# A change to a kernel

A Trainium2 kernel in raw Bass for eight cores. Each change is traced through the code before it is run; then its result is given, and at the end why.

## The inputs

From the reference program:

~~~python
D_MODEL = 1024
BATCH = 32
SEQ = 2048
DEPTH = 1
HEAD_DIM = 64
N_HEADS = D_MODEL // HEAD_DIM
N_HEADS_NA = N_HEADS // 2
N_HEADS_DIL = N_HEADS - N_HEADS_NA
GRID_W = 64
NA_ROWS_MAX = 8
NA_COLS = 16
DIL_PAIRS = ((128, 1), (512, 4), (2048, 16))
ROPE_THETA = 10000.0
N_GROUPS = 4
EXPERTS_PER_GROUP = 8
N_EXPERTS = N_GROUPS * EXPERTS_PER_GROUP
TOP_K_IN_GROUP = 2
D_EXPERT = 512
PLE_DIM = 256
EPS = 1e-6
NEG = -1e30
kernel_name = "hybrid_na_dilated_hiermoe_encoder"
def setup_inputs(seed: int = 0) -> dict:
    key = jax.random.key(seed)
    ks = jax.random.split(key, 23)
    f32 = jnp.float32
    D = D_MODEL
    na_w = N_HEADS_NA * HEAD_DIM
    dil_w = N_HEADS_DIL * HEAD_DIM
    def nrm(k, shape, sc):
        return sc * jax.random.normal(k, shape, f32)
    def gain(k, shape):
        return 1.0 + 0.05 * jax.random.normal(k, shape, f32)
    return {
        "x": nrm(ks[0], (BATCH, SEQ, D), 1.0),
        "p": nrm(ks[1], (DEPTH, BATCH, SEQ, PLE_DIM), 1.0),
        "g_attn": gain(ks[2], (DEPTH, D)),
        "w_qkv": nrm(ks[3], (DEPTH, D, 3 * D), D ** -0.5),
        "q_norm_na": gain(ks[4], (DEPTH, HEAD_DIM)),
        "k_norm_na": gain(ks[5], (DEPTH, HEAD_DIM)),
        "rpb_na": nrm(ks[6], (DEPTH, N_HEADS_NA, 2 * NA_ROWS_MAX - 1, 2 * NA_COLS - 1), 0.5),
        "q_norm_dil": gain(ks[7], (DEPTH, HEAD_DIM)),
        "k_norm_dil": gain(ks[8], (DEPTH, HEAD_DIM)),
        "g_out_na": gain(ks[9], (DEPTH, na_w)),
        "g_out_dil": gain(ks[10], (DEPTH, dil_w)),
        "w_o": nrm(ks[11], (DEPTH, D, D), D ** -0.5),
        "g_ffn": gain(ks[12], (DEPTH, D)),
        "w_router_group": nrm(ks[13], (DEPTH, D, N_GROUPS), D ** -0.5),
        "b_router_group": nrm(ks[14], (DEPTH, N_GROUPS), 0.01),
        "w_router_expert": nrm(ks[15], (DEPTH, N_GROUPS, D, EXPERTS_PER_GROUP), D ** -0.5),
        "b_router_expert": nrm(ks[16], (DEPTH, N_GROUPS, EXPERTS_PER_GROUP), 0.01),
        "w_exp_gate": nrm(ks[17], (DEPTH, N_EXPERTS, D, D_EXPERT), D ** -0.5),
        "w_exp_up": nrm(ks[18], (DEPTH, N_EXPERTS, D, D_EXPERT), D ** -0.5),
        "w_exp_down": nrm(ks[19], (DEPTH, N_EXPERTS, D_EXPERT, D), D_EXPERT ** -0.5),
        "g_ple": gain(ks[20], (DEPTH, D)),
        "w_ple_gate": nrm(ks[21], (DEPTH, D, D), D ** -0.5),
        "w_ple_proj": nrm(ks[22], (DEPTH, PLE_DIM, D), PLE_DIM ** -0.5),
    }
~~~

## The kernel

This version passes the check below. Parts that the changes do not touch are left out, as marked.

~~~python
import contextlib
import heapq
import numpy as np
import concourse.bass as bass
import concourse.mybir as mybir
from concourse.bass_utils import run_bass_kernel_spmd
F32 = mybir.dt.float32
BF16 = mybir.dt.bfloat16
U8 = mybir.dt.uint8
I32 = mybir.dt.int32
ALU = mybir.AluOpType
AF = mybir.ActivationFunctionType
AX = mybir.AxisListType
S = 2048
D = 1024
NCH = 16
NCORES = 8
EPS = 1e-6
SEM_EPOCH = 12000
class Buf:
    __slots__ = ("name", "last_w", "readers", "excl")
    def __init__(self, name="", excl=False):
        self.name = name
        self.last_w = None
        self.readers = []
        self.excl = excl
class Inst:
    __slots__ = ("eng", "fn", "deps", "is_dma", "dsem", "need_inc", "sem", "val", "odeps", "cost")
    def __init__(self, eng, fn, is_dma, dsem):
        self.eng = eng
        self.fn = fn
        self.deps = []
        self.is_dma = is_dma
        self.dsem = dsem
        self.need_inc = False
        self.sem = None
        self.val = None
        self.odeps = []
        self.cost = None
class DmaSem:
    def __init__(self, name, group=False, free=False):
        self.name = name
        self.free = free
        self.group = group
        self.count = 0
        self.handle = None
class Prog:
    ENGS = ("pe", "act", "dve", "pool", "sp")
    def __init__(self, nc):
        self.nc = nc
        self.E = {"pe": nc.tensor, "act": nc.scalar, "dve": nc.vector, "pool": nc.gpsimd, "sp": nc.sync}
        self.insts = []
        self.dsems = []
        self.last = {}
        self.dmas_since = []
        self.bar_deps = []
        self.bar_pending = set()
    def dma_sem(self, name, group=False, free=False):
        s = DmaSem(name, group, free)
        self.dsems.append(s)
        return s
    def barrier(self):
        carry = list(self.bar_deps) if self.bar_pending else []
        self.bar_deps = list(self.last.values()) + list(self.dmas_since) + carry
        self.bar_pending = set(self.ENGS)
        self.dmas_since = []
    def op(self, eng, fn, reads=(), writes=(), dsem=None, indep=False, extra=()):
        ins = Inst(eng, fn, dsem is not None, dsem)
        deps = {}
        xr = [b for b in reads if b.excl]
# ... lines 71 to 76 left out
        for b in reads_d:
            if b.last_w is not None:
                deps[id(b.last_w)] = b.last_w
        for b in writes_d:
            if b.last_w is not None:
                deps[id(b.last_w)] = b.last_w
            for r in b.readers:
                deps[id(r)] = r
        if eng in self.bar_pending:
            self.bar_pending.discard(eng)
            for d in self.bar_deps:
                if d.is_dma or d.eng != eng:
                    deps[id(d)] = d
        for d in extra:
            deps[id(d)] = d
        for d in deps.values():
            if d is ins:
                continue
            ins.odeps.append(d)
            if d.eng == "pe" and eng == "pe" and not d.is_dma and dsem is None:
                continue
            ins.deps.append(d)
            d.need_inc = True
        for b in reads:
            b.readers.append(ins)
        for b in writes:
            b.last_w = ins
            b.readers = []
        self.insts.append(ins)
        if ins.is_dma:
            if not dsem.free:
                self.dmas_since.append(ins)
        else:
            self.last[eng] = ins
        return ins
    def reorder(self, i0):
        seg = self.insts[i0:]
        n = len(seg)
        pos = {id(x): i for i, x in enumerate(seg)}
        succ = [[] for _ in range(n)]
        npred = [0] * n
        first, lastd = {}, {}
        for i, x in enumerate(seg):
            pre = {pos[id(d)] for d in x.odeps if id(d) in pos}
            if x.eng in first:
                pre.add(first[x.eng])
            else:
                first[x.eng] = i
            if x.is_dma:
                if id(x.dsem) in lastd:
                    pre.add(lastd[id(x.dsem)])
                lastd[id(x.dsem)] = i
            for p in pre:
                succ[p].append(i)
            npred[i] = len(pre)
        base = {"pe": (0.25, 0.0), "act": (0.4, 0.0), "dve": (0.4, 0.0), "pool": (0.4, 0.0), "sp": (0.35, 0.0)}
        free = {k: 0.0 for k in self.ENGS}
        fut = {k: [] for k in self.ENGS}
        rdy = {k: [] for k in self.ENGS}
        avail = [0.0] * n
        for i in range(n):
            if npred[i] == 0:
                heapq.heappush(fut[seg[i].eng], (0.0, i))
        out = []
        while len(out) < n:
            best = None
            for k in self.ENGS:
                t = free[k]
                while fut[k] and fut[k][0][0] <= t:
                    heapq.heappush(rdy[k], heapq.heappop(fut[k])[1])
                if rdy[k]:
                    s = t
                elif fut[k]:
                    s = fut[k][0][0]
                else:
                    continue
                if best is None or s < best[0]:
                    best = (s, k)
            s, k = best
            while fut[k] and fut[k][0][0] <= s:
                heapq.heappush(rdy[k], heapq.heappop(fut[k])[1])
            i = heapq.heappop(rdy[k])
            x = seg[i]
            if x.is_dma:
                c = 0.35 if k == "sp" else 1.0
                done = s + c + (x.cost or 4.0)
            else:
                c = x.cost or base[k][0]
                done = s + c
            free[k] = s + c
            out.append((s, i))
            for j in succ[i]:
                y = seg[j]
                r = done + (0.06 if y.eng == k and not x.is_dma else 0.22)
                if y.eng == k and not x.is_dma and k == "pe":
                    r = done
                if avail[j] < r:
                    avail[j] = r
                npred[j] -= 1
                if npred[j] == 0:
                    heapq.heappush(fut[y.eng], (avail[j], j))
        self.est = max(free.values())
        self.insts[i0:] = [seg[i] for _, i in out]
        for x in self.insts[i0:]:
            if not x.is_dma:
                self.last[x.eng] = x
    def emit(self, stack, final_wait=()):
        nc = self.nc
        ecount = {k: 0 for k in self.E}
        eepoch = {k: 0 for k in self.E}
        for ins in self.insts:
            if ins.is_dma:
                ins.dsem.count += 16
                ins.sem = ins.dsem
                ins.val = ins.dsem.count
            elif ins.need_inc:
                if ecount[ins.eng] >= SEM_EPOCH:
                    ecount[ins.eng] = 0
                    eepoch[ins.eng] += 1
# ... lines 196 to 199 left out
        for k in self.E:
            for ep in range(eepoch[k] + 1):
                handles[(k, ep)] = stack.enter_context(nc.semaphore(f"s_{k}_{ep}"))
        for s in self.dsems:
            s.handle = stack.enter_context(nc.semaphore(f"d_{s.name}"))
        self.nsem = len(handles) + len(self.dsems)
        waited = {k: {} for k in self.E}
        nwait = 0
        for ins in self.insts:
            e = self.E[ins.eng]
            need = {}
            for d in ins.deps:
                key = d.sem
                val = d.sem.count if (d.is_dma and d.sem.group) else d.val
                if need.get(key, 0) < val:
                    need[key] = val
            w = waited[ins.eng]
            for key, val in need.items():
                if w.get(key, 0) >= val:
                    continue
                w[key] = val
# ... lines 221 to 223 left out
            bi = ins.fn(e)
            if ins.is_dma:
                bi.then_inc(ins.dsem.handle, 16)
            elif ins.need_inc:
                bi.then_inc(handles[ins.sem], 1)
# ... lines 229 to 231 left out
class Arena:
    def __init__(self, nc, stack, nbytes):
        self.t = stack.enter_context(nc.sbuf_tensor("arena", [128, nbytes], U8))
        self.n = nbytes
        self.top = 0
        self.peak = 0
    def alloc(self, shape, dtype):
        isz = 2 if dtype == BF16 else 4
        n = int(np.prod(shape))
        size = (n * isz + 63) // 64 * 64
        off = self.top
        self.last_off = off
        self.top += size
        self.peak = max(self.peak, self.top)
        assert self.top <= self.n, f"SBUF arena overflow {self.top} > {self.n}"
        ap = self.t[:, off:off + n * isz].bitcast(dtype)
        if len(shape) == 2:
            ap = ap.rearrange("p (a b) -> p a b", a=shape[0])
        elif len(shape) == 3:
            ap = ap.rearrange("p (a b c) -> p a b c", a=shape[0], b=shape[1])
        return ap
def _rope_tables():
    half = 32
    inv = np.float32(10000.0) ** (-(np.arange(half, dtype=np.float32) / np.float32(half)))
    ang = np.arange(S, dtype=np.float32)[:, None] * inv[None, :].astype(np.float32)
    return np.cos(ang).astype(np.float32), np.sin(ang).astype(np.float32)
def _na_structure():
# ... lines 259 to 266 left out
    for dl in range(-3, 4):
        tiles.append(np.tile(colm, (2, 2)).astype(np.float32))
        tdelta.append(dl + 3)
    lists = []
    for qc in range(16):
        lst = []
        for kc in range(16):
            dl = kc - qc
            vm = np.zeros((128, 128), bool)
            for kr in range(2):
                for qr in range(2):
                    r2 = 2 * kc + kr
                    r = 2 * qc + qr
                    if row_start[r] <= r2 < row_start[r] + 8:
                        vm[kr * 64:(kr + 1) * 64, qr * 64:(qr + 1) * 64] = colm
            if not vm.any():
                continue
            assert abs(dl) <= 3
# ... lines 285 to 297 left out
def _na_bias_gather_index():
    p = np.arange(128)
    f = np.arange(128)
    kr = (p // 64)[:, None, None]
    kcol = (p % 64)[:, None, None]
    qr = (f // 64)[None, None, :]
    c = (f % 64)[None, None, :]
    dl = (np.arange(7) - 3)[None, :, None]
    ri = np.clip(2 * dl + kr - qr + 7, 0, 14) + 0 * c
    ci = np.clip(kcol - c + 15, 0, 30) + 0 * dl
    return ri.astype(np.int64), ci.astype(np.int64)
_NA_TILES, _NA_TDELTA, _NA_LISTS = _na_structure()
NT_NA = _NA_TILES.shape[1]
def _runs(ids):
    out = []
    s = 0
    for i in range(1, len(ids) + 1):
        if i == len(ids) or ids[i] != ids[i - 1] + 1:
            out.append((s, i - s))
            s = i
    return out
NE_X = 32
NT_MAX = 256
NWB = 5
QEND = 0.88
def build_program(nseq=4):
    nc = bass.Bass("TRN2", target_bir_lowering=False)
    def din(name, shape):
        return nc.dram_tensor(name, list(shape), F32, kind="ExternalInput").ap()
# ... lines 327 to 332 left out
    biasG = din("biasG", [8, 128, 7 * 128])
# ... lines 334 to 351 left out
    out = nc.dram_tensor("out", [nseq, S, D], F32, kind="ExternalOutput").ap()
    NTOK = nseq * S
    NCK = NTOK // 128
    CAP = NTOK
    RPE = CAP // 128
    NT = 2 * NTOK // 128 + NE_X
    dXM = nc.dram_tensor("dXM", [NTOK, D], F32).ap()
    dH = nc.dram_tensor("dH", [NTOK, D], BF16).ap()
    dPerm = nc.dram_tensor("dPerm", [NE_X * CAP, 2], I32).ap()
    dW = [nc.dram_tensor(f"dW{i}", [NE_X, 128, 2048], BF16).ap() for i in range(6)]
    dY = nc.dram_tensor("dY", [NT * 128, D], F32).ap()
    dHT = nc.dram_tensor("dHT", [NCH, 128, D], BF16).ap()
    dV = nc.dram_tensor("dV", [NCH, 128, 384], BF16).ap()
    dWq = nc.dram_tensor("dWq", [4, 128, 6144], BF16).ap()
    dWo = nc.dram_tensor("dWo", [2, 128, 4096], BF16).ap()
    dEB = nc.dram_tensor("dEB", [8, 128, NT_NA * 128], BF16).ap()
    dRp = nc.dram_tensor("dRp", [NCH, 128, 256], F32).ap()
    dTbl = nc.dram_tensor("dTbl", [2 * 128, 4], I32).ap()
    P = Prog(nc)
    stack = contextlib.ExitStack()
    ARN = 212736
    ar = Arena(nc, stack, ARN)
    AR0 = nc.sbuf_base - ARN
    ps = [stack.enter_context(nc.psum_tensor(f"ps{i}", [128, 512], F32))[:, :] for i in range(8)]
    bPS = [Buf(f"ps{i}", excl=True) for i in range(8)]
    def op(eng, fn, r=(), w=(), dsem=None, indep=False, extra=(), cost=None):
        x = P.op(eng, fn, r, w, dsem, indep, extra)
        x.cost = cost
        return x
    def fe(a):
        return int(np.prod(a.shape[1:]))
    def mm(o, lhsT, rhs, st, sp, r, w):
        c = max(0.06, fe(rhs) / 1950.0) * (4.0 if rhs.dtype == F32 else 1.0)
        op("pe", lambda e: e.matmul(o, lhsT=lhsT, rhs=rhs, start=st, stop=sp), r, w, cost=c)
    def tr(o, i, idn, r, w):
        op("pe", lambda e: e.transpose(o, i, idn), r, w, cost=0.3 if i.dtype == F32 else 0.07)
    def act(o, i, func, r, w, **kw):
        c = 0.17 + 0.00085 * fe(i) + (0.2 if "accum_out" in kw else 0.0)
        op("act", lambda e: e.activation(out=o, in_=i, func=func, **kw), r, w, cost=c)
    def tt(eng, o, a, b, opx, r, w):
        n = fe(o)
        if eng == "pool":
            c = 0.45 + 0.15 * n
        elif a.dtype == F32 or o.dtype == F32:
            c = 0.14 + 0.00107 * n
        else:
            c = 0.11 + 0.00062 * n
        op(eng, lambda e: e.tensor_tensor(out=o, in0=a, in1=b, op=opx), r, w, cost=c)
    def ts(eng, o, a, s1, s2, op0, op1, r, w):
        c = 0.25 if eng == "pool" else 0.12 + 0.00062 * fe(o)
        if s2 is None:
            op(eng, lambda e: e.tensor_scalar(out=o, in0=a, scalar1=s1, scalar2=None, op0=op0), r, w, cost=c)
        else:
            op(eng, lambda e: e.tensor_scalar(out=o, in0=a, scalar1=s1, scalar2=s2, op0=op0, op1=op1), r, w, cost=c)
    def stt(o, a, sc, b, op0, op1, r, w):
        op("dve", lambda e: e.scalar_tensor_tensor(out=o, in0=a, scalar=sc, in1=b, op0=op0, op1=op1), r, w,
           cost=0.2 + 0.00107 * fe(o))
    def cp(eng, o, i, r, w):
        if eng == "act":
            op("act", lambda e: e.copy(out=o, in_=i), r, w, cost=0.17 + 0.00083 * fe(o))
        else:
            op(eng, lambda e: e.tensor_copy(out=o, in_=i), r, w, cost=0.14 + 0.00107 * fe(o))
    def red(o, i, opx, r, w):
        op("dve", lambda e: e.tensor_reduce(out=o, in_=i, axis=AX.X, op=opx), r, w, cost=0.14 + 0.00106 * fe(i))
    def recip(o, i, r, w):
        op("dve", lambda e: e.reciprocal(out=o, in_=i), r, w, cost=0.15 + 0.0068 * fe(o))
    def dma(eng, o, i, r, w, dsem, indep=False):
        return op(eng, lambda e: e.dma_start(out=o, in_=i), r, w, dsem, indep)
    def gather(o, src_ap, idx, r, w, dsem):
        op("pool", lambda e: e.indirect_dma_start(out=o, out_offset=None, in_=src_ap,
                                                  in_offset=bass.IndirectOffsetOnAxis(ap=idx, axis=0)), r, w, dsem)
    def scatter(dst_ap, i, idx, r, w, dsem):
        op("pool", lambda e: e.indirect_dma_start(out=dst_ap, out_offset=bass.IndirectOffsetOnAxis(ap=idx, axis=0),
                                                  in_=i, in_offset=None), r, w, dsem)
    ident_f = ar.alloc([128], F32)
    ident_b = ar.alloc([128], BF16)
# ... lines 428 to 436 left out
    run = ar.alloc([5, NE_X], F32)
    persist_top = ar.top
    Wr = ar.alloc([8, 36], F32)
    brow = ar.alloc([36], F32)
# ... lines 441 to 445 left out
    QKT = [ar.alloc([4, S], BF16) for _ in range(2)]
    VT = [ar.alloc([NCH, 384], BF16) for _ in range(2)]
# ... lines 448 to 450 left out
    EB = [ar.alloc([NT_NA, 128], BF16) for _ in range(2)]
# ... lines 452 to 458 left out
    XT = [ar.alloc([D], F32) for _ in range(3)]
    htmp = [ar.alloc([D], F32) for _ in range(2)]
    junk = ar.alloc([D], BF16)
    col = [ar.alloc([4], F32) for _ in range(6)]
    setup_top = ar.top
    V23 = [ar.alloc([NCH, 384], BF16) for _ in range(2)]
    OT = [ar.alloc([4, S], BF16) for _ in range(2)]
    mainA_top = ar.top
    ar.top = setup_top
    hTf = ar.alloc([8, 128], F32)
    Lg = ar.alloc([4, 36], F32)
# ... lines 470 to 472 left out
    rk = [ar.alloc([4, NE_X], F32) for _ in range(2)]
    ar.top = mainA_top
    bC, bTri, bC2 = Buf("consts"), Buf("tri"), Buf("consts2")
    bWp, bWo = Buf("wp"), Buf("wo")
# ... lines 477 to 481 left out
    bPm = [Buf() for _ in range(6)]
    bEB = [Buf(), Buf()]
    bNf, bQb, bRp, bS8, bRb, bHt = ([Buf(), Buf()] for _ in range(6))
    bBt, bSqT, bHTf, bJ, bL, bRt = (Buf() for _ in range(6))
    bXT = [Buf() for _ in range(3)]
# ... lines 487 to 497 left out
    bDWo = [Buf(), Buf()]
    bDEB = [Buf() for _ in range(8)]
    bDRp = Buf()
    CONST = [bC, bC2]
    sC = P.dma_sem("const", group=True)
    sSc = P.dma_sem("scat", group=True, free=True)
    sCast = P.dma_sem("wcast", group=True, free=True)
    sPz = P.dma_sem("permz")
    sWp = P.dma_sem("wple", group=True, free=True)
    sG3 = P.dma_sem("g3")
    sWp_ = P.dma_sem("wp")
    sWo_ = P.dma_sem("wo")
    sHl = [P.dma_sem(f"hl{i}") for i in range(3)]
    sHs = [P.dma_sem(f"hs{i}") for i in range(3)]
    sVs = [P.dma_sem(f"vs{i}") for i in range(2)]
    sV23 = [P.dma_sem(f"v23{i}") for i in range(2)]
    sEBl = [P.dma_sem(f"ebl{i}") for i in range(2)]
    sRp = [P.dma_sem(f"rp{i}") for i in range(2)]
    sXl_ = [P.dma_sem(f"xa{i}") for i in range(3)]
    sXs = [P.dma_sem(f"xs{i}") for i in range(3)]
    sDh = [P.dma_sem(f"dh{i}") for i in range(2)]
    sSet = [P.dma_sem(f"set{i}") for i in range(4)]
    finals = []
    dma("sp", ident_f, c_ident[:, :], [], [bC], sC, True)
    dma("sp", cidx, c_idx[:, 0:2], [], [bC], sC, True)
    dma("sp", crow, c_row[0:1, :].to_broadcast([128, 264]), [], [bC], sC, True)
    dma("sp", Wr, c_wr.rearrange("p (k j) -> p k j", j=36), [], [bC], sC, True)
    dma("sp", brow, c_vec[0:1, 2048:2084].to_broadcast([128, 36]), [], [bC], sC, True)
    dma("sp", gain_na, c_vec[0:1, 0:512].to_broadcast([128, 512]), [], [bC], sC, True)
    dma("sp", g_ffn_bc, g_ffn[0:1, :].to_broadcast([128, D]), [], [bC], sC, True)
    dma("pool", tri, c_tri[:, :], [], [bTri], P.dma_sem("tri"))
    dma("pool", Mx, c_mx[:, :], [], [bTri], P.dma_sem("mx"))
    op("pool", lambda e: e.memset(ones_b, 1.0), [], [bC2])
    op("pool", lambda e: e.memset(mhalf, -0.5), [], [bC2])
    op("pool", lambda e: e.memset(epsc, EPS), [], [bC2])
    cp("dve", ident_b, ident_f, [bC], [bC2])
    ts("dve", gain_na[:, 0:256], gain_na[:, 0:256], 0.125, None, ALU.mult, None, [bC], [bC2])
    ts("dve", run[:, 0, :], crow[:, 0:32], float(CAP), None, ALU.mult, None, [bC], [bRun])
    for i in range(2):
        for z in (64, 256):
            op("pool", lambda e, i=i, z=z: e.memset(VT[i][:, :, z:z + 64], 1.0), [], bV[i])
    ncast = [0]
    def cast_part():
        n = ncast[0]
        if n >= 6 * NE_X:
            return
        ncast[0] += 1
        e, m = n // 6, n % 6
        src = (w_eg, w_eu, w_ed)[m // 2][e, :, 2048 * (m % 2):2048 * (m % 2) + 2048]
        dma("pool", dW[m][e], src, [], [bDW], sCast, True)
    def rsqrt(v, n, b, scale=1.0):
        act(v, v, AF.Ln, [b] + CONST, [b], scale=scale, bias=epsc)
        act(v, v, AF.Exp, [b], [b], scale=-0.5)
    stmp = {}
    def setup_steps():
        st = []
        ar.top = setup_top
        wf = [ar.alloc([4, 768], F32) for _ in range(2)]
        wb = ar.alloc([8, 768], BF16)
# ... lines 557 to 560 left out
        tb = ar.alloc([NCH, 4, 64], F32).rearrange("p c (m t) j -> p c m t j", m=2)
        assert ar.top <= mainA_top
        bW1 = [Buf(), Buf()]
        bW2, bCs, bTb = Buf(), Buf(), Buf()
        dma("sp", gat, g_attn[:, :], [], [bC], sC, True)
        dma("sp", got, c_gout[:, :], [], [bC], sC, True)
        dma("sp", cs[:, 0], c_cos.rearrange("(c p) j -> p c j", p=128), [], [bC], sC, True)
        dma("sp", cs[:, 1], c_sin.rearrange("(c p) j -> p c j", p=128), [], [bC], sC, True)
        dma("sp", gd, c_gd[0:1, :].to_broadcast([128, 256]), [], [bC], sC, True)
        def wq(p):
            def go():
                for h in range(2):
                    dma("sp", wf[h], w_qkv[p, :, 3072 * h:3072 * h + 3072].rearrange("p (k n) -> p k n", k=4), [],
                        [bW1[h]], sSet[h])
                    for k in range(4):
                        ts("dve", wb[:, 4 * h + k, :], wf[h][:, k, :], gat[:, 4 * h + k:4 * h + k + 1], None, ALU.mult,
                           None, [bW1[h]] + CONST, [bW2])
                dma("sp", dWq[p], wb.rearrange("p k n -> p (k n)"), [bW2], [bDWq[p]], sSet[2])
            return go
        def rp():
            for t in range(2):
                for m in range(2):
                    for h in range(2):
                        g = gd[:, 64 * t + 32 * (h ^ m):64 * t + 32 * (h ^ m) + 32]
                        o = tb[:, :, m, t, 32 * h:32 * h + 32]
                        sc = 0.125 if t == 0 else 1.0
                        if m == 1 and h == 0:
                            sc = -sc
                        stt(o, cs[:, m], sc, g.unsqueeze(1).to_broadcast([128, NCH, 32]), ALU.mult, ALU.mult,
                            CONST, [bTb])
            dma("sp", dRp.rearrange("c p n -> p c n"), tb.rearrange("p c m t j -> p c (m t j)"), [bTb], [bDRp], sSet[3])
        def wo_(g):
            def go():
                for h in range(2):
                    w2 = wf[h][:, 0:4, :].rearrange("p k n -> p (k n)")[:, 0:2048].rearrange("p (k n) -> p k n", k=2)
                    dma("sp", w2, w_o[g * 512 + 256 * h:g * 512 + 256 * h + 256, :].rearrange("(k p) n -> p k n", p=128),
                        [], [bW1[h]], sSet[h])
                    o2 = wb.rearrange("p k n -> p (k n)")[:, 2048 * h:2048 * h + 2048].rearrange("p (k n) -> p k n", k=2)
                    for k in range(2):
                        ts("dve", o2[:, k, :], w2[:, k, :], got[:, 4 * g + 2 * h + k:4 * g + 2 * h + k + 1], None,
                           ALU.mult, None, [bW1[h]] + CONST, [bW2])
                dma("sp", dWo[g], wb.rearrange("p k n -> p (k n)")[:, 0:4096], [bW2], [bDWo[g]], sSet[2])
            return go
        def eb(h):
            def go():
                bt = htmp[0][:, 0:896].rearrange("p (t f) -> p t f", f=128)
                nm = XTn
                e_ = EB[h % 2]
                dma("sp", bt, biasG[h].rearrange("p (t f) -> p t f", f=128), [], [bHt[0]], sSet[0])
                act(bt, bt, AF.Exp, [bHt[0]], [bHt[0]])
                for t in range(NT_NA):
                    pos = 6 - t if t < 7 else t
                    tt("dve", e_[:, pos, :], bt[:, _NA_TDELTA[t], :], nm[:, t, :], ALU.mult, [bHt[0]] + CONST,
                       [bEB[h % 2]])
                dma("sp", dEB[h], e_.rearrange("p t f -> p (t f)"), [bEB[h % 2]], [bDEB[h]], sSet[3])
            return go
        ar.top = setup_top
        XTn = QKT[1].rearrange("p a t -> p (a t)")[:, 0:2 * NT_NA * 128].bitcast(F32).rearrange("p (t f) -> p t f", f=128)
        dma("sp", XTn, c_na.rearrange("p (t f) -> p t f", f=128), [], [bC], sC, True)
        zI = QKT[1].rearrange("p a t -> p (a t)")[:, 4096:6144].bitcast(I32)
        def zero():
            bz = Buf()
            op("pool", lambda e: e.memset(zI, 0), [], [bz])
            nz = 2 * NE_X * CAP // 128
            dPz = dPerm.rearrange("(p n) o -> p (n o)", p=128)
            for z0 in range(0, nz, 1024):
                zl = min(1024, nz - z0)
                dma("sp", dPz[:, z0:z0 + zl], zI[:, 0:zl], [bz], [Buf()], sPz)
            stmp["zero"] = P.insts[-1]
        wq(0)()
        dma("sp", Wp.rearrange("p k n -> p (k n)"), dWq[0], [bDWq[0]], [bWp], sWp_)
        st += [eb(h) for h in range(8)]
        st += [wq(p) for p in range(1, 4)] + [rp, wo_(0), wo_(1), zero]
        return st
    QA, QB, M0, M1 = 4, 5, 6, 7
    SB = [0, 1]
    OB = [2, 3]
    def load_wp(p):
        dma("sp", Wp.rearrange("p k n -> p (k n)"), dWq[p], [bDWq[p]], [bWp], sWp_)
    def load_wo(g):
        dma("sp", Wo.rearrange("p k n -> p (k n)"), dWo[g], [bDWo[g]], [bWo], sWo_)
    def qkv_steps(s, p, par):
        is_na = p < 2
        xs = x[s].rearrange("(c p) d -> c p d", p=128)
        def hload(c):
            dma("sp", hT[c % 3].rearrange("p k t -> p (k t)"), dHT[c], [bDHT[c]], [bHT[c % 3]], sHl[c % 3])
        def xload(c):
            dma("sp", XT[c % 3], xs[c], [], [bXT[c % 3]], sXl_[c % 3])
        def norm(c):
# ... lines 650 to 653 left out
            rsqrt(cl, 1, bCol[i], 1.0 / D)
            ts("dve", hb, XT[c % 3], cl, None, ALU.mult, None, [bXT[c % 3], bCol[i]], [bHt[i]])
            m = M0 + i
            pt = ps[m].bitcast(BF16)
            for k in range(8):
                tr(pt[:, k * 128:(k + 1) * 128], hb[:, k * 128:(k + 1) * 128], ident_b, [bHt[i]] + CONST, [bPS[m]])
            cp("act", hT[c % 3], pt.rearrange("p (k t) -> p k t", k=8), [bPS[m]], [bHT[c % 3]])
            dma("sp", dHT[c], hT[c % 3].rearrange("p k t -> p (k t)"), [bHT[c % 3]], [bDHT[c]], sHs[c % 3])
        def rload(c):
            dma("sp", rope[c % 2].rearrange("p m t j -> p (m t j)"), dRp[c], [bDRp], [bRp[c % 2]], sRp[c % 2])
        def qk_mm(c):
            for k in range(8):
                mm(ps[QA], hT[c % 3][:, k, :], Wp[:, k, 0:512], k == 0, k == 7, [bHT[c % 3], bWp], [bPS[QA]])
        def v_mm(c):
            for k in range(8):
                mm(ps[QB][:, 0:256], hT[c % 3][:, k, :], Wp[:, k, 512:768], k == 0, k == 7,
                   [bHT[c % 3], bWp], [bPS[QB]])
        def post1(c):
            i = c % 2
            act(nf[i], ps[QA], AF.Square, [bPS[QA]], [bNf[i]])
            red(s8[i], nf[i].rearrange("p (h d) -> p h d", h=8), ALU.add, [bNf[i]], [bS8[i]])
            rsqrt(s8[i], 8, bS8[i], 1.0 / 64)
        def postv(c):
            vd = VT[par][:, c, :]
            v4 = vd.rearrange("p (a b j) -> p a b j", a=2, b=3)[:, :, 0:3:2, :]
            op("act", lambda e: e.copy(out=v4, in_=ps[QB][:, 0:256].rearrange("p (a b j) -> p a b j", a=2, b=2)),
               [bPS[QB]], [bV[par][c]])
            if not is_na:
                dma("sp", dV[c], vd, [bV[par][c]], [bDV[c]], sVs[c % 2])
        def post2(c):
# ... lines 684 to 688 left out
            else:
                for t in range(2):
# ... lines 691 to 697 left out
                    tt("dve", v4, v4, cg, ALU.mult, [bNf[i], bRp[i]], [bNf[i]])
                tt("dve", qb[i], nf[i], Bt, ALU.add, [bNf[i], bBt], [bQb[i]])
        def tr_(c):
            i = c % 2
            pt = ps[QB].bitcast(BF16)[:, 512:1024]
            for j in range(4):
                tr(pt[:, j * 128:(j + 1) * 128], qb[i][:, j * 128:(j + 1) * 128], ident_b, [bQb[i]] + CONST, [bPS[QB]])
            cp("act", QKT[par][:, :, c * 128:(c + 1) * 128], pt.rearrange("p (a t) -> p a t", a=4),
               [bPS[QB]], [bQK[par][c]])
# ... lines 707 to 709 left out
        else:
            st.append(lambda: (hload(0), hload(1)))
        if not is_na:
            st.append(lambda: rload(0))
        for c in range(NCH + 1):
# ... lines 715 to 731 left out
    def v_lhsT(base, c, hl):
        a = base[:, c, :]
        o = 192 * (hl // 2) + 64 * (hl % 2)
        return a[:, o:o + 128]
    def units(p, hl, half):
# ... lines 737 to 771 left out
        def win(kt, q0, q1, L):
            a = max(q0, 128 * kt - 64, 0)
            b = min(q1, 128 * kt + 192, L)
            return a, b
# ... lines 776 to 803 left out
        for g in groups:
            ms = []
            for it in g:
# ... lines 807 to 812 left out
                L = 512 // it["st"]
# ... lines 814 to 823 left out
        group = p // 2
# ... lines 825 to 828 left out
        def eb_load(hl):
            h8 = 4 * (p % 2) + hl
            dma("sp", EB[hl % 2].rearrange("p t f -> p (t f)"), dEB[h8], [bDEB[h8]], [bEB[hl % 2]], sEBl[hl % 2])
# ... lines 832 to 900 left out
            def go():
                for bk in range(2):
                    b = OB[bk]
                    ro = slice(64 * sub, 64 * sub + 64)
                    rdn = slice(64 - 64 * sub, 128 - 64 * sub)
                    q4 = 2 * half + bk
                    r_ = rb[bk]
                    act(r_[ro, :], ps[b][rdn, :], AF.Ln, [bPS[b]], [bRb[bk]])
                    act(r_[ro, :], r_[ro, :], AF.Exp, [bRb[bk]], [bRb[bk]], scale=-1.0)
                    tt("dve", OT[group][ro, gp, 512 * q4:512 * q4 + 512], ps[b][ro, :], r_[ro, :], ALU.mult,
                       [bPS[b], bRb[bk]], [bOT[group][gp][q4]])
# ... lines 912 to 942 left out
    def v23_load():
        for vi, f in ((0, 4), (1, 16)):
            if vi == 0:
                for kt in range(4):
                    src = dV[4 * kt:4 * kt + 4].rearrange("c p n -> (c p) n").rearrange("(p r) n -> p r n", r=4)
                    dst = V23[0].rearrange("p (r k) n -> p k r n", k=4)[:, kt]
                    dma("sp", dst, src, bDV, [bV23[0], bHTf, bL, bRt], sV23[0])
            else:
                src = dV.rearrange("c p n -> (c p) n").rearrange("(p r) n -> p r n", r=16)
                dma("sp", V23[1], src, bDV, [bV23[1], bHTf, bL, bRt], sV23[1])
    def wo_steps(s, g, chunks):
# ... lines 954 to 956 left out
        def load(c):
            dma("sp", XT[c % 3], src[c], [bXM[s * NCH + c]] if g else [], [bXT[c % 3]], sXl_[c % 3])
        def stat(q4):
            for pr in range(4):
                act(sqT[:, pr, :], OT[g][:, pr, 512 * q4:512 * q4 + 512], AF.Square, [bOT[g][pr][q4]], [bSqT])
            for c4 in range(4):
                for pr in range(4):
                    mm(ps[M0][:, c4:c4 + 1], sqT[:, pr, 128 * c4:128 * c4 + 128], ones_b[:, 0:1], pr == 0, pr == 3,
                       [bSqT] + CONST, [bPS[M0]])
            act(col[2], ps[M0][:, 0:4], AF.Ln, [bPS[M0]] + CONST, [bCol[2]], scale=1.0 / 512, bias=epsc)
            act(col[2], col[2], AF.Exp, [bCol[2]], [bCol[2]], scale=-0.5)
        def wo(c):
            X = XT[c % 3]
            for db in range(2):
                m = M0 + db
                for pr in range(4):
                    mm(ps[m], OT[g][:, pr, 128 * c:128 * c + 128], Wo[:, pr, 512 * db:512 * db + 512], pr == 0, pr == 3,
                       [bOT[g][pr][c // 4], bWo], [bPS[m]])
                xs = X[:, 512 * db:512 * db + 512]
                stt(xs, ps[m], col[2][:, c % 4:c % 4 + 1], xs, ALU.mult, ALU.add, [bPS[m], bCol[2], bXT[c % 3]], [bXT[c % 3]])
            dma("sp", dst[c], X, [bXT[c % 3]], [bXM[s * NCH + c]], sXs[c % 3])
        def ffn_a(c):
            i = c % 2
            X = XT[c % 3]
            cl = col[3 + i][:, 0:1]
            act(junk, X, AF.Square, [bXT[c % 3]], [bJ, bCol[3 + i]], accum_out=cl)
            rsqrt(cl, 1, bCol[3 + i], 1.0 / D)
            stt(htmp[i], X, cl, g_ffn_bc, ALU.mult, ALU.mult, [bXT[c % 3], bCol[3 + i]] + CONST, [bHt[i]])
            dma("pool", dH[s * S + c * 128:s * S + (c + 1) * 128, :], htmp[i], [bHt[i]], [bDHs[i]], sDh[i])
        def ffn_b(c):
            i = c % 2
            for k in range(8):
                m = M0 + k // 4
                tr(ps[m][:, (k % 4) * 128:(k % 4 + 1) * 128], htmp[i][:, k * 128:(k + 1) * 128], ident_f,
                   [bHt[i]] + CONST, [bPS[m]])
            cp("act", hTf[:, 0:4, :], ps[M0].rearrange("p (k t) -> p k t", k=4), [bPS[M0]], [bHTf])
            cp("dve", hTf[:, 4:8, :], ps[M1].rearrange("p (k t) -> p k t", k=4), [bPS[M1]], [bHTf])
            for k in range(8):
                mm(ps[M0][:, 0:36], hTf[:, k, :], Wr[:, k, :], k == 0, k == 7, [bHTf] + CONST, [bPS[M0]])
            tt("dve", Lg[:, c % 4, :], ps[M0][:, 0:36], brow, ALU.add, [bPS[M0]] + CONST, [bL])
# ... lines 997 to 1008 left out
    def route(G):
        R = [rtmp[:, i, :, :] for i in range(10)]
        rd = [bL, bRt] + CONST
        wr = [bRt]
        L = Lg
        def b3(ap2, n):
            return ap2.unsqueeze(2).to_broadcast([128, 4, n])
        def one_first(o, v, m, n):
            tt("dve", o, v, b3(m, n), ALU.is_equal, rd, wr)
            t = R[9][:, :, 0:n]
            tt("dve", t, o, crow[:, 256:256 + n].unsqueeze(1).to_broadcast([128, 4, n]), ALU.mult, rd, wr)
            mx = R[8][:, :, 0]
            red(mx, t, ALU.max, rd, wr)
            tt("dve", o, t, b3(mx, n), ALU.is_equal, rd, wr)
# ... lines 1023 to 1091 left out
    def merge(streams):
        prog = []
        for i, (l, a, b) in enumerate(streams):
            for j in range(len(l)):
                prog.append((a + (b - a) * (j + 0.5) / len(l), i, j))
        for _, i, j in sorted(prog):
            streams[i][0][j]()
# ... lines 1099 to 1105 left out
    WHY = "the table holds indices made by the routing arithmetic, which stay in range for all counts"
    def setup_phase():
# ... lines 1108 to 1112 left out
        T = ar.alloc([NE_X], F32)
# ... lines 1114 to 1119 left out
        E = [ar.alloc([NE_X], F32) for _ in range(2)]
# ... lines 1121 to 1139 left out
        def lookup(o, c3, rowvec):
            tt("dve", tmp, c3, rowvec.unsqueeze(1).to_broadcast([128, 2, NE_X]), ALU.mult, rd, wr)
            red(o, tmp, ALU.add, rd, wr)
        ej, ejm, it, row, tf = (ar.alloc([2], F32) for _ in range(5))
# ... lines 1144 to 1213 left out
    def own(name, a, b):
        ar.alloc([a, b], BF16)
        t = nc.alloc_sbuf_tensor_at(name, [128, a * b], BF16, offset=AR0 + ar.last_off)
        return t[:, :].rearrange("p (a b) -> p a b", a=a)
    def expert_phase(W, bW0, mid):
# ... lines 1219 to 1221 left out
        bHt = [Buf() for _ in range(2)]
# ... lines 1223 to 1235 left out
        def g_(j):
            gather(hG[j % 4], dH[:, :], permI[:, j:j + 1], [bPermI, bDH], [bHg[j % 4]], sGa[j % 4])
        def t_(j):
            for k in range(8):
                tr(pT[:, k * 128:(k + 1) * 128], hG[j % 4][:, k * 128:(k + 1) * 128], ident_b,
                   [bHg[j % 4]] + CONST, [bPS[0]])
            cp("act", hGT[j % 2], pT.rearrange("p (k t) -> p k t", k=8), [bPS[0]], [bHt[j % 2]])
        def temps(tag, i0, i1, loads):
            out_ = []
            for i in range(i0, i1):
                for nm in (f"{tag}_tmp_{i}",) + ((f"{tag}_tmp_load_arena_{i}",) if loads else ()):
                    try:
                        nc.lookup_reg(nm)
                    except ValueError:
                        continue
                    out_.append(nm)
            return out_
        def free(e, names):
            for nm in names:
                e.free_register(bass.RegisterHandle(nm, e.engine))
        def wmm(o, lhsT, j, k, st, sp, r, w, extra=()):
# ... lines 1257 to 1286 left out
        def ta(j):
            for k in range(4):
                tr(pA[:, k * 128:(k + 1) * 128], av[j % 2][:, k * 128:(k + 1) * 128], ident_b,
                   [bAv[j % 2]] + CONST, [bPS[1]])
            cp("act", aT[j % 2], pA[:, 0:512].rearrange("p (k t) -> p k t", k=4), [bPS[1]], [bAt[j % 2]])
        def dn(j):
            y = Yt[j % 3]
            for db in range(2):
                b = 6 + db
                for f in range(4):
                    dlast[j] = wmm(ps[b][:, :], aT[j % 2][:, f, :], j, 16 + 2 * f + db, f == 0, f == 3,
                                   [bAt[j % 2]], [bPS[b]])
                cp("dve", y[:, db * 512:(db + 1) * 512], ps[b][:, :], [bPS[b]], [bYt[j % 3]])
            dma("sp", dY[128 * j:128 * j + 128, :], y, [bYt[j % 3]], [bYd[j % 3]], sY[j % 3])
# ... lines 1301 to 1336 left out
    def final_phase(Wpg, Wpp, bWp):
        NX = 8
        XM = [ar.alloc([D], F32) for _ in range(NX)]
# ... lines 1340 to 1360 left out
        def load(c):
            dma("sp", XM[c % NX], dXM[128 * c:128 * c + 128, :], [bXM[c]], [bXl[c % NX]], sXl[c % NX])
        def loadp(g):
            dma("pool", pb[g % 3], pflat[512 * g:512 * g + 512, :].rearrange("(c p) f -> p c f", p=128),
                [], [bPb[g % 3]], sPb[g % 3])
        def addy(c, k):
            op("pool", lambda e: e.indirect_dma_start(
                out=XM[c % NX], out_offset=None, in_=dY[:, :],
                in_offset=bass.IndirectOffsetOnAxis(ap=posI[:, k, c:c + 1], axis=0), compute_op=ALU.add),
               [bPosI] + bYd, [bXl[c % NX]], sY1[k][c % NX])
        def stat(c):
            i = c % 4
            act(junk, XM[c % NX], AF.Square, [bXl[c % NX]], [bJ, bSq[i]], accum_out=sq[i])
            ts("pool", sq[i], sq[i], 1.0 / D, EPS, ALU.mult, ALU.add, [bSq[i]], [bSq[i]])
            tt("pool", sq[i], sq[i], mhalf[:, 0:1], ALU.pow, [bSq[i]] + CONST, [bSq[i]])
        def hrow(c):
            stt(h3[c % 2], XM[c % NX], sq[c % 4], g_bc3, ALU.mult, ALU.mult,
                [bXl[c % NX], bSq[c % 4], bG3], [bH3[c % 2]])
        def trans(c):
            n = c % 2
            pt = ps[n][:, :].bitcast(BF16)
            for k in range(8):
                tr(pt[:, k * 128:(k + 1) * 128], h3[n][:, k * 128:(k + 1) * 128], ident_b, [bH3[n]] + CONST, [bPS[n]])
            cp("act", h3T[n], pt.rearrange("p (k t) -> p k t", k=8), [bPS[n]], [bH3T[n]])
            p2 = ps[2 + n][:, :].bitcast(BF16)
            for k in range(2):
                tr(p2[:, k * 128:(k + 1) * 128], pb[(c // 4) % 3][:, c % 4, k * 128:(k + 1) * 128], ident_b,
                   [bPb[(c // 4) % 3]] + CONST, [bPS[2 + n]])
            cp("act", pTb[n], p2[:, 0:256].rearrange("p (k t) -> p k t", k=2), [bPS[2 + n]], [bPTb[n]])
        def gate(c, db):
            n = c % 2
            pg, pp = 4 + db, 6 + db
            for k in range(2):
                mm(ps[pp][:, :], pTb[n][:, k, :], Wpp[:, k, db * 512:(db + 1) * 512], k == 0, k == 1,
                   [bPTb[n], bWp], [bPS[pp]])
            for k in range(8):
                mm(ps[pg][:, :], h3T[n][:, k, :], Wpg[:, k, db * 512:(db + 1) * 512], k == 0, k == 7,
                   [bH3T[n], bWp], [bPS[pg]])
        def outp(c, db):
            o = ost[c % 3]
            cs = slice(db * 512, (db + 1) * 512)
            act(sg[db], ps[4 + db][:, :], AF.Sigmoid, [bPS[4 + db]], [bSg[db]])
            tt("dve", sg[db], ps[6 + db][:, :], sg[db], ALU.mult, [bPS[6 + db], bSg[db]], [bSg[db]])
            tt("dve", o[:, cs], sg[db], XM[c % NX][:, cs], ALU.add, [bSg[db], bXl[c % NX]], [bOs[c % 3]])
        def store(c):
            dma("sp", oflat[128 * c:128 * c + 128, :], ost[c % 3], [bOs[c % 3]], [Buf()], sOo[c % 3])
        for c in range(-7, NCK):
            def ok(v):
                return 0 <= v < NCK
# ... lines 1410 to 1417 left out
            if ok(c):
                gate(c, 0)
            if ok(c + 1):
                hrow(c + 1)
                trans(c + 1)
            if ok(c):
                outp(c, 0)
                gate(c, 1)
            if ok(c + 2):
                stat(c + 2)
            if ok(c):
                outp(c, 1)
                store(c)
    tokF = XT[0][:, 0:NCK]
    dma("sp", tokF, c_idx[:, 2:2 + NCK], [], [bXT[0]], sXl_[0])
    cp("dve", tokw[:, 0, :, 0], tokF, [bXT[0]], [bC2])
    cp("dve", tokw[:, 1, :, 0], tokF, [bXT[0]], [bC2])
    setup = setup_steps()
    merge([(qkv_steps(0, 0, 0), 0.0, 1.0), (setup, 0.0, 0.95)])
    P.barrier()
    iA = len(P.insts)
    load_wp(1)
    nslot = 4 * nseq
    for t in range(nslot):
        s, p = t // 4, t % 4
        streams = []
        if p >= 2:
            v23_load()
        streams.append((attn_steps(s, p, t % 2), 0.0, 1.0))
        if t + 1 < nslot:
            q = qkv_steps((t + 1) // 4, (t + 1) % 4, (t + 1) % 2)
            if t + 2 < nslot:
                q.append(lambda t=t: load_wp((t + 2) % 4))
            streams.append((q, 0.0, QEND))
        if p == 2:
            load_wo(0)
            streams.append((wo_steps(s, 0, list(range(16))), 0.0, 0.95))
        elif p < 2 and s > 0:
            if p == 0:
                load_wo(1)
# ... lines 1458 to 1462 left out
    merge([(wo_steps(nseq - 1, 1, list(range(16))), 0.0, 1.0)])
    while ncast[0] < 6 * NE_X:
        cast_part()
    P.reorder(iA)
    P.barrier()
    ar.top = persist_top
    permI = ar.alloc([256], I32)
    slotw = ar.alloc([256], F32)
# ... lines 1471 to 1475 left out
    bG3 = Buf("g3")
    mark_c = ar.top
    ar.alloc([NWB, 12288], BF16)
    W6 = [nc.alloc_sbuf_tensor_at(f"wx{m}", [128, NWB * 2048], BF16, offset=AR0 + ar.last_off + NWB * 4096 * m)
# ... lines 1480 to 1486 left out
    def mid():
        positions(Bv)
        dma("pool", Wpg, w_pg.rearrange("(k p) n -> p k n", p=128), [], [bWp], sWp, True)
        dma("sp", g_bc3, g_ple[0:1, :].to_broadcast([128, D]), [], [bG3], sG3)
        dma("pool", Wpp, w_pp.rearrange("(k p) n -> p k n", p=128), [], [bWp], sWp, True)
    expert_phase(W6, bW0, mid)
    P.barrier()
    ar.top = mark_c
    final_phase(Wpg, Wpp, bWp)
    fw = finals
    P.emit(stack, final_wait=fw)
    build_program.info = dict(ninst=len(P.insts), nwait=P.nwait, nsem=P.nsem, sbuf_peak=ar.peak)
    return nc
def _host_inputs(inp, nseq_per_core, ncores):
# ... lines 1501 to 1506 left out
    cvec[0, 0:256] = np.tile(f32(inp["q_norm_na"]).reshape(64), 4)
    cvec[0, 256:512] = np.tile(f32(inp["k_norm_na"]).reshape(64), 4)
    cvec[0, 512:768] = np.tile(f32(inp["q_norm_dil"]).reshape(64), 4)
    cvec[0, 768:1024] = np.tile(f32(inp["k_norm_dil"]).reshape(64), 4)
# ... lines 1511 to 1517 left out
    def pack(w, k):
        w = f32(w)
        n = w.shape[2]
        return np.ascontiguousarray(w.reshape(32, k, 128, n).transpose(0, 2, 1, 3).reshape(32, 128, k * n))
# ... lines 1522 to 1529 left out
    def step(f):
        v = np.array([f(e) for e in range(32)], np.float32)
        d = np.zeros(32, np.float32)
        d[:31] = v[1:] - v[:-1]
        return d
# ... lines 1535 to 1585 left out
def kernel(**inputs):
    B = np.asarray(inputs["x"]).shape[0]
    nseq = B // NCORES
    nc = build_program(nseq=nseq)
    maps = _host_inputs(inputs, nseq, NCORES)
    res = run_bass_kernel_spmd(nc, maps, core_ids=list(range(NCORES)))
    outs = [np.asarray(r["out"], dtype=np.float32) for r in res.results]
    return np.concatenate(outs, axis=0)
~~~

## The check

Each version is built for the chip and then run in the instruction-level simulator with its race detector on. The run must end, and the outputs must be finite and agree with the reference within bounds. A version can fail by a data race, a semaphore race, a deadlock, NaN or inf, wrong values, a read of memory that it has not written, or a refusal by the build. The simulator fills memory that was never written with NaN and refuses most reads of bytes that still belong to an earlier tile.

## Change 1, to the kernel above

~~~diff
--- before.py
+++ after.py
@@ -1,5 +1,4 @@
 import contextlib
-import heapq
 import numpy as np
 import concourse.bass as bass
 import concourse.mybir as mybir
@@ -44,6 +43,30 @@
         self.group = group
         self.count = 0
         self.handle = None
+def _push(h, x):
+    h.append(x)
+    i = len(h) - 1
+    while i and h[(i - 1) // 2] > x:
+        h[i] = h[(i - 1) // 2]
+        i = (i - 1) // 2
+    h[i] = x
+def _pop(h):
+    top, x = h[0], h.pop()
+    n = len(h)
+    if n:
+        i = 0
+        while True:
+            c = 2 * i + 1
+            if c >= n:
+                break
+            if c + 1 < n and h[c + 1] < h[c]:
+                c += 1
+            if h[c] >= x:
+                break
+            h[i] = h[c]
+            i = c
+        h[i] = x
+    return top
 class Prog:
     ENGS = ("pe", "act", "dve", "pool", "sp")
     def __init__(self, nc):
@@ -115,9 +138,15 @@
         pos = {id(x): i for i, x in enumerate(seg)}
         succ = [[] for _ in range(n)]
         npred = [0] * n
-        first, lastd = {}, {}
+        first, lastd, grp = {}, {}, {}
+        for i, x in enumerate(seg):
+            if x.is_dma and x.dsem.group:
+                grp.setdefault(id(x.dsem), set()).add(i)
         for i, x in enumerate(seg):
             pre = {pos[id(d)] for d in x.odeps if id(d) in pos}
+            for d in x.odeps:
+                if d.is_dma and d.dsem.group and not d.dsem.free:
+                    pre |= grp.get(id(d.dsem), set())
             if x.eng in first:
                 pre.add(first[x.eng])
             else:
@@ -136,14 +165,14 @@
         avail = [0.0] * n
         for i in range(n):
             if npred[i] == 0:
-                heapq.heappush(fut[seg[i].eng], (0.0, i))
+                _push(fut[seg[i].eng], (0.0, i))
         out = []
         while len(out) < n:
             best = None
             for k in self.ENGS:
                 t = free[k]
                 while fut[k] and fut[k][0][0] <= t:
-                    heapq.heappush(rdy[k], heapq.heappop(fut[k])[1])
+                    _push(rdy[k], _pop(fut[k])[1])
                 if rdy[k]:
                     s = t
                 elif fut[k]:
@@ -154,8 +183,8 @@
                     best = (s, k)
             s, k = best
             while fut[k] and fut[k][0][0] <= s:
-                heapq.heappush(rdy[k], heapq.heappop(fut[k])[1])
-            i = heapq.heappop(rdy[k])
+                _push(rdy[k], _pop(fut[k])[1])
+            i = _pop(rdy[k])
             x = seg[i]
             if x.is_dma:
                 c = 0.35 if k == "sp" else 1.0
@@ -174,7 +203,7 @@
                     avail[j] = r
                 npred[j] -= 1
                 if npred[j] == 0:
-                    heapq.heappush(fut[y.eng], (avail[j], j))
+                    _push(fut[y.eng], (avail[j], j))
         self.est = max(free.values())
         self.insts[i0:] = [seg[i] for _, i in out]
         for x in self.insts[i0:]:
@@ -1433,7 +1462,9 @@
     cp("dve", tokw[:, 0, :, 0], tokF, [bXT[0]], [bC2])
     cp("dve", tokw[:, 1, :, 0], tokF, [bXT[0]], [bC2])
     setup = setup_steps()
+    iS = len(P.insts)
     merge([(qkv_steps(0, 0, 0), 0.0, 1.0), (setup, 0.0, 0.95)])
+    P.reorder(iS)
     P.barrier()
     iA = len(P.insts)
     load_wp(1)
~~~

### Trace

1. Hunks in order.
 - `import heapq` goes away.
 - `_push` and `_pop` are new list heaps.
 - `reorder` gains `grp`, the set of segment indices per group DMA semaphore, added to `pre` for non-free groups.
 - Four places in `reorder` call the new heap instead of `heapq`.
 - `iS = len(P.insts)` follows `setup = setup_steps()`, and `P.reorder(iS)` runs after the setup merge and before `P.barrier()`. This touches the order of the setup instructions: semaphores `sSet[0..3]`, `sPz`, `sHs`, `sXl_`; buffers `htmp`, `EB`, `wf`, `wb`, `tb`, `zI`; banks QA, QB, M0, M1.

2. Heap. `_push` appends, then shifts parents down while `h[(i-1)//2] > x`. Pushing 5, 3, 4 gives [5], [3,5], [3,5,4]. `_pop` evaluates `h[0]` first, then `h.pop()`: top = 3, x = 4, n = 2. The child at 1 is 5, 5 >= 4 breaks, and h becomes [4,5]. With one element, `h.pop()` empties the list and n = 0 returns top. Keys (time, index) and plain indices are unique, so the pop order is the sorted order that heapq gives. Any other use of `heapq` would raise NameError; every printed use in `reorder` is replaced.

3. `grp`. Can it form a cycle, leaving `out` short and `best` as None? The non-free group is `sC` alone; `sCast`, `sSc` and `sWp` carry `free=True`. Every printed `sC` DMA, including `gat`, `got`, `cs`, `gd` and `XTn`, is recorded while `setup_steps()` runs or earlier. `iS` is taken after that call, so no printed `sC` DMA lies in the segment and `grp.get` yields an empty set. The same holds for the `iA` segment. No edge, hence no cycle.

4. Group waits. `emit` makes a consumer wait for `d.sem.count`, the total. All `sC` DMAs stand ahead of index `iS` and keep their place, so a constant reader moved early still waits on DMAs already earlier in the SP queue. No deadlock arises there. The order that `reorder` returns respects `odeps`, so each wait points to an earlier instruction.

5. DMA values. `emit` numbers each semaphore in list order, and `lastd` keeps DMAs of one semaphore in their old order. `stmp["zero"]` holds the Inst object of the last `sPz` store; it remains last on `sPz`, so its value is still the total.

6. Does `lastd` replace an order that the SP queue used to give? It is a scheduling edge, not a wait. Take `sSet[0]`: `eb(0)` to `eb(7)` load `bt`, then `wq(1)` loads `wf[0]`. Between eb loads the buffer `bHt[0]` gives true waits. From `eb(7)` to `wq(1)` the buffers differ. Formerly the `dEB[7]` store stood between them on SP and waited for the DVE products, hence for the load. Now the `wf[0]` load becomes ready at modelled load end + 0.22, the same instant as the Exp on `bt`, so it can be placed ahead of the `dEB[7]` store.

7. Following that: the Exp waits for `sSet[0]` at the value of `eb(7)`'s load, and the `wf[0]` load may be in flight with it. The Trainium skill's DMA page warns that two in-flight DMAs sharing one semaphore can fill a count early. So the overlap is a genuine suspicion. How is that construct treated here?
 `sSet[3]` gives a comparison inside the base. `dEB[h]` and `dEB[h+1]` leave from different `EB` slots, nothing waits for store h before store h+1 is issued, and the products of `eb(h+2)` wait for the value of store h (for h = 0: 16 while the second store brings the count toward 32). Both stores are on SP. That version passes, so two same-queue DMAs on one semaphore with an intermediate wait are not by themselves reported. The `sSet[0]` pair is also on SP, with the 458 KB `bt` load issued before the 1.5 MB `wf` load. The point does not close strictly; it stays a residual risk.

8. `sSet[1]` and `sSet[2]`: successive `wf[1]` loads are tied by `bW1[1]` readers, and successive `wb` stores by `bW2`, whose next writers wait for the store as a reader. `sHs[c%3]` goes with `hT[c%3]`, and `sRp[c%2]` with `rope[c%2]`. These close.

9. Aliases without a shared Buf. `zI` takes elements 4096 to 6143 of `QKT[1]`, `XTn` the first 256·NT_NA. The memset of `zI` is on Pool with a fresh `bz` and so had no wait on the DVE readers of `XTn` before either; its possible overlap in time is unchanged by the reorder. `wf`, `wb`, `tb` are separate allocations with their own Bufs, used only by setup steps and covered by the later barrier. `htmp[0]` is named `bHt[0]` both in `eb` and in `norm` (partly left out), so eb loads and norm rows stay chained in recorded order. `qkv_steps(0,0,0)` writes `QKT[0]`, away from `XTn` and `zI`.

10. PSUM. `v_mm` accumulates in QB columns 0:256 and `tr_` writes the other half of QB. Every PE instruction names `bPS[QB]` as a write, so `odeps` includes the preceding writer although PE-to-PE semaphores are dropped. The scheduler therefore cannot slide a transpose between k = 0 and k = 7. QA, M0 and M1 follow the same rule. Evacuating copies carry semaphore waits.

11. Barrier. `P.reorder(iS)` resets `self.last` to the new last instruction per engine, and then `P.barrier()` reads it, with `dmas_since` naming every setup DMA. First trip after it: `load_wp(1)` on SP takes the whole set. Phase A's first instruction per engine remains first through `first`. A stale `last` is excluded because the barrier comes after the reorder.

12. Engine epochs: `emit` (partly left out) counts in list order after reordering, so values rise along each queue. No new operand, allocation or bank is added, so space and legality are unchanged.

13. Weighing. Data order rests on `ins.odeps.append(d)`, recorded before the PE exemption, and holds everywhere traced. The riskiest new access is the `wf[0]` load on `sSet[0]` overlapping `eb(7)`'s load; the base's `sSet[3]` pairs are the same shape on the same queue. The forecast is a pass, with a semaphore race as the main alternative.

Verdict before the run: it passes the check (chance of passing: 75 in 100).

### Result

The version failed with a semaphore race.

~~~text
SemaphoreRace: Activation (I-935) waits for semaphore $137 d_set0 >= 144, which can be met by SP (I-904) (incremented it to 144) and also by SP (I-932) (incremented it to 160): on hardware the wait may pass after either.
~~~

## Trying a fix

Steps 6 and 7 found this. With `wq(0)`, `eb(7)`'s load is the ninth on `sSet[0]`: I-904, 144. I-932, 160, is `wq(1)`'s `wf[0]` load; I-935 is the Exp. The repair separates unchained streams, including `sSet[3]`'s alternating `EB` stores and `rp` store.

~~~diff
--- before.py
+++ after.py
@@ -546,5 +546,5 @@
     sXs = [P.dma_sem(f"xs{i}") for i in range(3)]
     sDh = [P.dma_sem(f"dh{i}") for i in range(2)]
-    sSet = [P.dma_sem(f"set{i}") for i in range(4)]
+    sSet = [P.dma_sem(f"set{i}") for i in range(5)]
     finals = []
     dma("sp", ident_f, c_ident[:, :], [], [bC], sC, True)
@@ -636,5 +636,5 @@
                 nm = XTn
                 e_ = EB[h % 2]
-                dma("sp", bt, biasG[h].rearrange("p (t f) -> p t f", f=128), [], [bHt[0]], sSet[0])
+                dma("sp", bt, biasG[h].rearrange("p (t f) -> p t f", f=128), [], [bHt[0]], sSet[4])
                 act(bt, bt, AF.Exp, [bHt[0]], [bHt[0]])
                 for t in range(NT_NA):
@@ -642,5 +642,5 @@
                     tt("dve", e_[:, pos, :], bt[:, _NA_TDELTA[t], :], nm[:, t, :], ALU.mult, [bHt[0]] + CONST,
                        [bEB[h % 2]])
-                dma("sp", dEB[h], e_.rearrange("p t f -> p (t f)"), [bEB[h % 2]], [bDEB[h]], sSet[3])
+                dma("sp", dEB[h], e_.rearrange("p t f -> p (t f)"), [bEB[h % 2]], [bDEB[h]], sEBl[h % 2])
             return go
         ar.top = setup_top
~~~

Each `bt` load on `sSet[4]` waits for the products that followed the previous load's Exp wait; `wf[0]` loads stay chained through `bW1[0]`. Stores on `sEBl[h % 2]` are chained through their `EB` slot, and the barrier separates them from later loads. `rp` has `sSet[3]` alone. The change costs one semaphore and no SBUF. The reordered setup may still hide a race in left-out lines, but the printed chains favour a pass. Chance of passing: 85 in 100.

The patched version passed the check.

The run confirms that moving the `bt` loads to `sSet[4]` and the `dEB` stores to `sEBl[h % 2]` clears the report; no chip ran the patched version. The patch cures the fault. It gives up no part of the change: the setup is still reordered and the two loads may still overlap. The store hunk was not tested alone, so its need is not proven.

## Why change 1 failed

The Trainium skill's DMA page gives the deciding rule: a later DMA's early engine increments can fill a wait, for example 128 + 12 + 4 = 144, so on hardware Exp may read a partly landed `bt`. Before the change, SP's `dEB[7]` store waited, through the DVE products, for that Exp and so for its wait. `lastd` sorts the list but adds nothing to `ins.deps`, so the increments of I-932 are ordered neither after the Exp's wait nor after the increments of I-904 that this wait counts.

The trace in hindsight. Step 6 found the exact pair, and step 7 let it go. It argued that the base passes with two overlapping `sSet[3]` stores on SP, so two such DMAs are "not by themselves reported". A pass of other instructions under another order does not show that a wait is safe. The printed code gives no edge from `dEB[h]`'s store to `dEB[h+1]`'s, so why the base drew no report there is not settled.

The size argument, `bt` issued first and smaller, also fails: the skill's DMA page says completion is not FIFO per issuing engine. Step 6's own remark that `lastd` is "a scheduling edge, not a wait", joined to the page's warning that two in-flight DMAs sharing one semaphore can fill a count early, pointed to the failure before the run.

Step 13 repeated the same reasoning when it called the pairs "the same shape on the same queue". The doubt about `sSet[3]` does not carry into the patched version, where `sEBl[h % 2]` gives each `EB` slot its own semaphore. The failing run shows one report, on `d_set0`, so it does not tell whether the `sSet[3]` stores would be reported too.

To carry over. When a scheduler may reorder DMAs, check for each semaphore with intermediate waits that the increments of a later DMA on it are ordered after the wait, or after all the increments which that wait counts. Either order is enough. A list-order edge or a shared queue alone gives neither.
